# A change to a kernel

A Trainium2 kernel in raw Bass for eight cores. Each change is traced through the code before it is run; then its result is given, and at the end why.

## The inputs

From the reference program:

~~~python
D_MODEL = 1024
BATCH = 8
SEQ = 2048
DEPTH = 2
N_MIXERS = 2
N_LAYERS_A = (DEPTH + 1) // 2
N_LAYERS_B = DEPTH // 2
D_CONV = D_MODEL
CONV_WIDTH = 31
HEAD_DIM = 64
N_HEADS_B = D_MODEL // HEAD_DIM
D_ATTN = N_HEADS_B * HEAD_DIM
DILATED_GROUPS = ((128, 1), (512, 4), (2048, 16))
N_GROUPS = len(DILATED_GROUPS)
BLOCK = 128
IN_COLS_B = N_GROUPS * 3 * D_ATTN + D_ATTN
NORM_EPS = 1e-6
NEG_INF = -1e30
def setup_inputs(seed: int = 0) -> dict:
    key = jax.random.key(seed)
    ks = jax.random.split(key, 16)
    f32 = jnp.float32
    nrm = lambda k, shape, s: jax.random.normal(k, shape, f32) * s
    return {
        "x": nrm(ks[0], (BATCH, SEQ, D_MODEL), 1.0),
        "c": nrm(ks[1], (BATCH, D_MODEL), 1.0),
        "norm_g": 1.0 + nrm(ks[2], (DEPTH, D_MODEL), 0.05),
        "ada_w": nrm(ks[3], (DEPTH, D_MODEL, 3 * D_MODEL), D_MODEL ** -0.5),
        "ada_b": nrm(ks[4], (DEPTH, 3 * D_MODEL), 0.02),
        "a_w_in": nrm(ks[5], (N_LAYERS_A, D_MODEL, 3 * D_CONV), D_MODEL ** -0.5),
        "a_conv_w": nrm(ks[6], (N_LAYERS_A, CONV_WIDTH, D_CONV), CONV_WIDTH ** -0.5),
        "a_conv_b": nrm(ks[7], (N_LAYERS_A, D_CONV), 0.02),
        "a_ln_g": 1.0 + nrm(ks[8], (N_LAYERS_A, D_CONV), 0.05),
        "a_ln_b": nrm(ks[9], (N_LAYERS_A, D_CONV), 0.02),
        "a_w_out": nrm(ks[10], (N_LAYERS_A, D_CONV, D_MODEL), D_CONV ** -0.5),
        "b_w_in": nrm(ks[11], (N_LAYERS_B, D_MODEL, IN_COLS_B), D_MODEL ** -0.5),
        "b_q_norm": 1.0 + nrm(ks[12], (N_LAYERS_B, N_GROUPS, HEAD_DIM), 0.05),
        "b_k_norm": 1.0 + nrm(ks[13], (N_LAYERS_B, N_GROUPS, HEAD_DIM), 0.05),
        "b_w_out": nrm(ks[14], (N_LAYERS_B, D_ATTN, D_MODEL), D_ATTN ** -0.5),
    }
~~~

## The kernel

This version passes the check below. Parts that the changes do not touch are left out, as marked.

~~~python
import numpy as np
import concourse.bass as bass
import concourse.mybir as mybir
from concourse.bass_utils import run_bass_kernel_spmd
F32 = mybir.dt.float32
BF16 = mybir.dt.bfloat16
AF = mybir.ActivationFunctionType
ALU = mybir.AluOpType
S = 2048
D = 1024
NT = 16
DILS = (1, 4, 16)
EPS = 1e-6
KW = 31
NVEC = 48 + 8 + 8 + 128 + 9
V_NG = (0, 8)
V_SHB = (16, 32)
V_SCB = (24, 40)
V_LNG, V_LNB = 48, 56
V_CONVB = 64
V_QG = 192
V_KG = V_QG + 6
SEMS = (
    "vecs_in", "cT_in", "cst_in", "consts_set", "silu_c", "sc2h", "screp", "gq8",
    "mod_mm", "modT", "modA", "later_mm", "gate",
    "ss", "std", "rstd_x", "xn_pool", "xn_dve", "hT_tr", "hT_raw", "hT_act", "hT_dve",
    "ag_mm", "sig", "u", "taps_pool", "taps_dve", "conv_mm", "c", "c_moved", "csq", "s1_mm", "s2_mm", "s1", "s2",
    "mu", "mu2", "var", "lnvar", "rstd_c", "nmr",
    "z0_mm", "sz0", "cn", "cnm", "sn", "uz", "wo0_in", "out_mm", "og", "x_add",
    "v_ones", "item_mm", "sq", "nrm_mm", "ln_q", "rstd_q", "qk", "vt", "turn_mm", "v",
    "sz1", "s_mm", "pexp", "pmask", "pv_mm", "ln_den", "rden", "onum", "uT", "wo1_in",
)
class Arena:
    def __init__(self, nc, nbytes):
        self.nbytes = nbytes
        self.t = nc.alloc_sbuf_tensor("arena", [128, nbytes // 4], F32)
        self.tb = self.t.bitcast(BF16)
        self.off = 0
        self.limit = nbytes
    def reset(self, off=0):
        self.off = off
    def alloc(self, shape, dtype):
        n = 1
        for s_ in shape:
            n *= s_
        esz = 4 if dtype == F32 else 2
        nb = (n * esz + 31) // 32 * 32
        o = self.off
        self.off += nb
        assert self.off <= self.limit, f"arena overflow {self.off} > {self.limit}"
        if dtype == F32:
            ap = self.t[:, o // 4: o // 4 + n]
        else:
            ap = self.tb[:, o // 2: o // 2 + n]
        if len(shape) == 2:
            return ap.rearrange("p (a b) -> p a b", a=shape[0])
        if len(shape) == 3:
            return ap.rearrange("p (a b c) -> p a b c", a=shape[0], b=shape[1])
        return ap
def rem(q):
    return q // 4 + 4 * (q % 4)
CONV_LAG = 9
READ_AT = {4 * _cc + 5: _cc for _cc in range(8)}
Z_AHEAD, OUT_LAG, TURN_LAG = 6, 9, 22
TAIL = TURN_LAG + 8 * 2 + 5
LAST_TURN = 4
LATER = [(0, 2, j) for j in range(4)] + [(1, part, j) for part in range(3) for j in range(4)]
LATER_Z = {n: k for k, n in enumerate((1, 3, 5, 7, 8, 10, 11, 13, 14, 16, 17, 19))}
LATER_1 = {n: k + 12 for k, n in enumerate((4, 6, 8, 10))}
GATES_BEFORE = [0]
for _l, _part, _j in LATER:
    GATES_BEFORE.append(GATES_BEFORE[-1] + (1 if _part == 2 else 0))
LAG = 13
ITEMS = [(kind, 0, r) for r in range(4) for kind in "qkv"]
# ... lines 75 to 77 left out
NI = len(ITEMS)
def count_before(kinds):
    n = [0]
    for kind, _, _ in ITEMS:
        n.append(n[-1] + (1 if kind in kinds else 0))
    return n
QK_BEFORE, Z_BEFORE = count_before("qk"), count_before("z")
TURN0 = 17
V_ORDER = sorted([(TURN0 + k4, 1, 0, k4) for k4 in range(4)]
                 + [(i, 0, g, r) for i, (kind, g, r) in enumerate(ITEMS) if kind == "v" and g > 0])
V_DONE = {(g, b4): n + 1 for n, (_, _, g, b4) in enumerate(V_ORDER)}
WTILES = [(0, "q"), (0, "k"), (0, "v"), (0, "z"), (1, "q"), (1, "k"), (1, "v"), (2, "q"), (2, "k"), (2, "v")]
WT = {t: i for i, t in enumerate(WTILES)}
WT_LAST = [max(i for i, (kind, g, _) in enumerate(ITEMS) if (g, kind) == t) for t in WTILES]
PACKS = []
for _h in range(2):
    for _p in range(8):
        PACKS.append((_h, 0, None, [(kb, 256 if kb < 15 else 128, 256 * (kb % 2)) for kb in (2 * _p, 2 * _p + 1)]))
for _r in range(4):
    for _h in range(2):
# ... lines 98 to 100 left out
NP = len(PACKS)
NP0 = 16
NU = 6 * 4
NREG = 3
STEPS = 8 * NI + LAG + 4
NEARLY = 5
FIRST_OUT = STEPS - 2 * NEARLY + 1
def item_at(t):
    return divmod(t, NI) if 0 <= t < 8 * NI else None
def pack_at(a):
    return divmod(a, NP) if 0 <= a < 8 * NP else None
def build():
    nc = bass.Bass("TRN2", target_bir_lowering=False, dynamic_dma_scratch_size=4096)
    sem = {n: nc.alloc_semaphore(n) for n in SEMS}
    xy_moved = [nc.alloc_semaphore(f"xy_moved{i}") for i in range(NT)]
    gbias_in = [nc.alloc_semaphore(f"gbias_in{i}") for i in range(4)]
    ada_in = [nc.alloc_semaphore(f"ada_in{i}") for i in range(2)]
    later_in = [nc.alloc_semaphore(f"later_in{i}") for i in range(2)]
    w0s_in = [nc.alloc_semaphore(f"w0s_in{i}") for i in range(2)]
    w0z_in = [nc.alloc_semaphore(f"w0z_in{i}") for i in range(8)]
    u_moved = [nc.alloc_semaphore(f"u_moved{i}") for i in range(4)]
    uph_in = [nc.alloc_semaphore(f"uph_in{i}") for i in range(2)]
    c_out = [nc.alloc_semaphore(f"c_out{i}") for i in range(4)]
    taps_in = [nc.alloc_semaphore(f"taps_in{i}") for i in range(2)]
    st_out = nc.alloc_semaphore("st_out")
    st_in = [nc.alloc_semaphore(f"st_in{i}") for i in range(4)]
    em_in = [nc.alloc_semaphore(f"em_in{i}") for i in range(2)]
    w1_in = [nc.alloc_semaphore(f"w1_in{i}") for i in range(len(WTILES))]
    uT_out = [nc.alloc_semaphore(f"uT_out{i}") for i in range(4)]
    uT_in = [nc.alloc_semaphore(f"uT_in{i}") for i in range(7)]
    def dram(name, shape, kind="ExternalInput"):
        return nc.dram_tensor(name, list(shape), F32, kind=kind).ap()
    x_d = dram("x", [S, D])
    cT_d = dram("cT", [128, 8])
    vecs_d = dram("vecs", [128, NVEC])
    gateb_d = dram("gateb", [1, 2 * D])
    adaw_d = dram("ada_w", [24, 128, 2 * D])
    w0_d = dram("w0", [8, 128, 2 * D])
    w0z_d = dram("w0z", [8, 128, D])
    taps_d = dram("taps", [8, 128, 16 * 3 * 16])
    wo0_d = dram("wo0", [D, D])
# ... lines 142 to 146 left out
    uT_d = nc.dram_tensor("uT_keep", [7, 128, S], BF16, kind="Internal").ap()
    u_d = nc.dram_tensor("conv_in", [8, 16, 128, 128], BF16, kind="Internal").ap()
    c_d = nc.dram_tensor("conv_out", [8, 128, 16, 128], BF16, kind="Internal").ap()
    st_d = nc.dram_tensor("conv_stats", [2, S], F32, kind="Internal").ap()
    x_c = x_d.rearrange("(i r) d -> r i d", r=16)
    y_c = y_d.rearrange("(i r) d -> r i d", r=16)
    xs = nc.alloc_sbuf_tensor("xs", [128, NT, D], F32)
    hT = nc.alloc_sbuf_tensor("hT", [128, 8, S], BF16)
    cst = nc.alloc_sbuf_tensor("cstb", [128, 392], BF16)
    ident = cst[:, 0:128]
    bdones = cst[:, 128:256]
    class_sum = cst[:, 256:384]
    pick = cst[:, 384:392]
    ones_f = nc.alloc_sbuf_tensor("ones_f", [128, 128], F32)
    vecs = nc.alloc_sbuf_tensor("vecs_s", [128, NVEC], F32)
    cT = nc.alloc_sbuf_tensor("cTs", [128, 8], F32)
    sc2 = nc.alloc_sbuf_tensor("sc2", [128, 8, 2], F32)
    sc2h_t = nc.alloc_sbuf_tensor("sc2h", [128, 8, 2], BF16)
    modT = nc.alloc_sbuf_tensor("modT", [128, 2, 16], F32)
    modA = nc.alloc_sbuf_tensor("modA", [128, 2, 8], F32)
    gate_rep = nc.alloc_sbuf_tensor("gate_rep", [128, 2, D], F32)
    ss = nc.alloc_sbuf_tensor("ss", [128, NT], F32)
    rs = nc.alloc_sbuf_tensor("rs", [128, NT], F32)
    gq8 = nc.alloc_sbuf_tensor("gq8", [128, 6], F32)
    epsb = nc.alloc_sbuf_tensor("epsb", [128, 1], F32)
    banks = [nc.alloc_psum_tensor(f"bank{i}", [128, 512], F32) for i in range(8)]
    bankb = [b.bitcast(BF16) for b in banks]
    ar = Arena(nc, (nc.sbuf_bytes_remaining - 64) // 32 * 32)
# ... lines 175 to 182 left out
    ar.limit = top
    ar.reset()
    xn0 = [ar.alloc([4, D], BF16) for _ in range(2)]
    sc2h = sc2h_t[:, :, :]
    adaslot = [[ar.alloc([8, 256], BF16) for _ in range(4)] for _ in range(2)]
    ar.reset()
    cTb = ar.alloc([8, S], BF16)
    zsl0 = [ar.alloc([8, 128], BF16) for _ in range(8)]
    mark0 = ar.off
    cph = ar.alloc([16, 128], BF16)
    csq = [ar.alloc([512], BF16) for _ in range(4)]
    wsl = [ar.alloc([8, 256], BF16) for _ in range(2)]
    ub = ar.alloc([16, 128], BF16)
    uph = [ar.alloc([16, 128], BF16) for _ in range(2)]
    taps = [ar.alloc([48, 16], BF16) for _ in range(2)]
    tapm = [ar.alloc([24, 16, 8], BF16) for _ in range(3)]
    sig = [ar.alloc([512], F32) for _ in range(2)]
    ar.reset(mark0)
    xn1 = ar.alloc([4, D], BF16)
    sqx = ar.alloc([D], BF16)
    S1 = ar.alloc([S], F32)
    S2 = ar.alloc([S], F32)
    t1 = ar.alloc([512], F32)
    og0 = ar.alloc([512], F32)
    t2 = [ar.alloc([512], F32) for _ in range(2)]
    st = t2[0].rearrange("p (a i) -> p a i", a=4)
    szt = [ar.alloc([512], BF16) for _ in range(4)]
    wo0s = ar.alloc([8, D], BF16)
    ar.reset()
    q0 = [ar.alloc([S], BF16) for _ in range(2)]
    k0 = ar.alloc([S], BF16)
    VT = ar.alloc([S], BF16)
    sqt = [ar.alloc([512], BF16) for _ in range(2)]
    sdt = [ar.alloc([512], F32) for _ in range(2)]
    qr = {(g, h): ar.alloc([NREG, 512], BF16) for g in (1, 2) for h in range(2)}
    kr = {g: ar.alloc([NREG, 512], BF16) for g in (1, 2)}
    w1sl = w1sl + [ar.alloc([8, 128], BF16) for _ in range(4)]
    assert ar.off <= mark0
    ar.reset(mark0)
    P0 = [ar.alloc([31 * 128], BF16) for _ in range(2)]
    uT = ar.alloc([S], BF16)
    Vt = [ar.alloc([16, 192], BF16) for _ in range(3)]
    Em = [ar.alloc([6, 256], BF16), top_em1]
    w1sl = w1sl + [ar.alloc([8, 128], BF16) for _ in range(2)]
    sz1 = gate_rep[:, 0, :].bitcast(BF16)
    PT_all = ar.alloc([4, 512], BF16)
    PT = [PT_all[:, i, :] for i in range(4)]
# ... lines 230 to 235 left out
    def sp_program(e):
        e.dma_start(out=vecs[:, :], in_=vecs_d).then_inc(sem["vecs_in"], 16)
        e.dma_start(out=cT[:, :], in_=cT_d).then_inc(sem["cT_in"], 16)
        for tt in range(NT):
            e.dma_start(out=xs[:, tt, :], in_=x_c[rem(tt)]).then_inc(xy_moved[tt], 16)
        for n in range(32 + CONV_LAG):
            cc, r = divmod(n, 4)
# ... lines 243 to 247 left out
            if co >= 0:
                e.wait_ge(sem["c"], 4 * co + j + 1)
                e.dma_start(out=c_d[co][:, 4 * j:4 * j + 4, :], in_=cph[:, 4 * j:4 * j + 4, :]).then_inc(c_out[j], 16)
            if n in (16, 18, 20, 22):
                l, half = divmod((n - 16) // 2, 2)
                e.dma_start(out=gate_rep[:, l, half * 512:half * 512 + 512],
                            in_=gateb_d[0:1, l * D + half * 512:l * D + half * 512 + 512].broadcast_to([128, 512])
                            ).then_inc(gbias_in[2 * l + half], 16)
            cb = READ_AT.get(n)
            if cb is not None:
                if cb >= 2:
                    e.wait_ge(sem["conv_mm"], 4 * (cb - 1))
                for k in range(4):
                    e.wait_ge(u_moved[k], 16 * (cb + 1))
                e.dma_start(out=uph[cb % 2][:, :, :], in_=u_d[cb].rearrange("q (a g) i -> (q a) g i", a=8)
                            ).then_inc(uph_in[cb % 2], 16)
        e.wait_ge(sem["rstd_c"], 1)
        e.wait_ge(sem["nmr"], 1)
        for k in range(2):
            e.dma_start(out=st_d[k].rearrange("(q i) -> q i", i=128), in_=st[0:128:8, 2 * k + 1, :]).then_inc(st_out, 16)
        e.wait_ge(st_out, 32)
        for r in range(4):
            for k, S_ in ((0, S2), (1, S1)):
                e.dma_start(out=S_[:, r * 512:(r + 1) * 512],
                            in_=st_d[k:k + 1, r * 512:(r + 1) * 512].broadcast_to([128, 512])).then_inc(st_in[r], 16)
        for hp in range(7):
            for r in range(4):
                e.wait_ge(sem["uT"], 8 * hp + 2 * r + 2)
                e.dma_start(out=uT_d[hp][:, r * 512:(r + 1) * 512], in_=uT[:, r * 512:(r + 1) * 512]).then_inc(uT_out[r], 16)
        e.wait_ge(sem["item_mm"], 8 * NI)
        for r in range(4):
            e.wait_ge(uT_out[r], 112)
        for hp in range(7):
            e.dma_start(out=hT[:, hp, :], in_=uT_d[hp]).then_inc(uT_in[hp], 16)
        for tt in range(NT):
            e.wait_ge(sem["x_add"], 32 + 2 * (tt + 1))
            e.dma_start(out=y_c[rem(tt)], in_=xs[:, tt, :]).then_inc(xy_moved[tt], 16)
        for tt in range(NT):
            e.wait_ge(xy_moved[tt], 32)
    def pe_program(e):
        hold = {b: None for b in range(8)}
        def take(b, s_, n):
            if hold[b] is not None:
                e.wait_ge(*hold[b])
            hold[b] = (sem[s_], n)
        def columns(slot, b, o):
            for blk in range(2):
                for dc in range(8):
                    mm = e.matmul(banks[b][:, o + 2 * blk:o + 2 * blk + 2], lhsT=slot[:, dc, 128 * blk:128 * blk + 128],
                                  rhs=sc2h[:, dc, :], start=(dc == 0), stop=(dc == 7))
            return mm
        def modulation(part):
            e.wait_ge(ada_in[part], 64)
            if part == 0:
                e.wait_ge(sem["sc2h"], 1)
            take(part, "modT", part + 1)
            for j in range(4):
                mm = columns(adaslot[part][j], part, 4 * j)
            mm.then_inc(sem["mod_mm"], 1)
        def later(k, b):
            l, part, j = LATER[k]
            e.wait_ge(later_in[k % 2], 16 * (k // 2 + 1))
            if part < 2:
                take(b, "modT", 2 + k - GATES_BEFORE[k] + 1)
                mm = columns(laterslot[k % 2 + 2 * (k // 12)], b, 0)
            else:
                if k == 0:
                    e.wait_ge(sem["screp"], 8)
                take(b, "gate", GATES_BEFORE[k] + 1)
                for dc in range(8):
                    mm = e.matmul(banks[b][:, 0:256], lhsT=screp[:, dc, :], rhs=laterslot[k % 2 + 2 * (k // 12)][:, dc, :],
# ... lines 319 to 363 left out
        def conv_tile(m):
            cc, j = divmod(m, 4)
            if j == 0:
                e.wait_ge(uph_in[cc % 2], 16 * (cc // 2 + 1))
            if m % 4 == 0:
                e.wait_ge(sem["taps_dve"], 2 * (m // 4 + 1))
            elif m % 4 == 2:
                e.wait_ge(sem["taps_pool"], m // 4 + 1)
            b = 4 + m % 2
            take(b, "c", m + 1)
            for k in range(4):
                g, o = 4 * j + k, 128 * k
                for shift in range(3):
                    mm = e.matmul(banks[b][:, o + shift:o + 128],
                                  lhsT=tapm[m // 2 % 3][:, 3 * (g % 8) + shift, :, :].rearrange("p a c -> p (a c)"),
                                  rhs=uph[cc % 2][:, g, 0:128 - shift], start=(shift == 0), stop=(shift == 2))
            mm.then_inc(sem["conv_mm"], 1)
        def conv_stats(m):
            e.wait_ge(sem["c"], m + 1)
            e.matmul(banks[6][:, :], lhsT=class_sum, rhs=cph[:, 4 * (m % 4):4 * (m % 4) + 4, :],
                     start=(m == 0), stop=(m == 31)).then_inc(sem["s1_mm"], 1)
            e.wait_ge(sem["csq"], m + 1)
            e.matmul(banks[7][:, :], lhsT=class_sum, rhs=csq[m % 4][:, :],
                     start=(m == 0), stop=(m == 31)).then_inc(sem["s2_mm"], 1)
        def z_tile(n):
            t4, cc = divmod(n, 8)
            if t4 == 0:
                e.wait_ge(w0z_in[cc], 16)
            take(n % 4, "sz0", n + 1)
            for dc in range(8):
                mm = e.matmul(banks[n % 4][:, :], lhsT=zsl0[cc][:, dc, :], rhs=hT[:, dc, t4 * 512:(t4 + 1) * 512],
                              start=(dc == 0), stop=(dc == 7))
            mm.then_inc(sem["z0_mm"], 1)
        def out_tile0(n):
            t4, tt = n // 8, n // 2
            if n % 8 == 0:
                e.wait_ge(sem["uz"], 8 * (t4 + 1))
            if n == 0:
                e.wait_ge(sem["wo0_in"], 128)
            pb = 4 + n % 2
            take(pb, "og", n + 1)
            for kc in range(8):
                mm = e.matmul(banks[pb][:, :], lhsT=cTb[:, kc, tt * 128:(tt + 1) * 128],
                              rhs=wo0s[:, kc, (n % 2) * 512:(n % 2 + 1) * 512], start=(kc == 0), stop=(kc == 7))
            mm.then_inc(sem["out_mm"], 1)
        for n in range(32 + CONV_LAG + 1):
            if n == CONV_LAG + 1:
                take(6, "s1", 1)
                take(7, "s2", 1)
            if n < 32:
                ag_tile(n)
            elif n < 36:
                z_tile(n - 32)
            if 0 <= n - CONV_LAG < 32:
                conv_tile(n - CONV_LAG)
            if n - CONV_LAG - 1 >= 0:
                conv_stats(n - CONV_LAG - 1)
        for n in range(4, 8):
            z_tile(n)
        for n in range(TAIL):
            if 0 <= n - OUT_LAG < 32:
                out_tile0(n - OUT_LAG)
            if 8 <= n + Z_AHEAD < 32:
                z_tile(n + Z_AHEAD)
            if n in LATER_Z:
                later(LATER_Z[n], 6 + LATER_Z[n] % 2)
            t4, k = divmod(n - TURN_LAG, 8)
            if 0 <= t4 < 3 and k < 4:
                transposes(1, t4, xn1, (2 * k, 2 * k + 1))
        def norm_sum(t):
            hp, it = divmod(t, NI)
            n = 24 * hp + QK_BEFORE[it]
            e.wait_ge(sem["sq"], n + 1)
            take(4, "ln_q", n + 1)
            e.matmul(banks[4][:, :], lhsT=bdones, rhs=sqt[n % 2][:, :], start=True, stop=True).then_inc(sem["nrm_mm"], 1)
        def has_norm(t):
            at = item_at(t)
            return at is not None and ITEMS[at[1]][0] in "qk"
        def project(t):
            hp, it = divmod(t, NI)
            kind, g, r = ITEMS[it]
            w = w1sl[WT[(g, kind)]]
            if it == 0 or (g, kind) not in [(g_, k_) for k_, g_, _ in ITEMS[:it]]:
                e.wait_ge(w1_in[WT[(g, kind)]], 16 * (hp + 1))
            if hp == 0 and it < 12:
                e.wait_ge(sem["hT_act"], 8 + 4 * (r + 1))
                e.wait_ge(sem["hT_dve"], 24 + 4 * (r + 1))
            b = it % 4
            if kind == "v" and g > 0:
                take(b, "v", 12 * hp + V_DONE[g, r])
                for blk in range(4):
                    first, last, by = (128 * blk, 128 * blk + 128, 1) if g == 1 else (blk, 512, 4)
                    for dc in range(8):
                        mm = e.matmul(banks[b][:, blk * 128:(blk + 1) * 128],
                                      lhsT=hT[:, dc, 512 * r + first:512 * r + last:by], rhs=w[:, dc, :],
                                      start=(dc == 0), stop=(dc == 7))
                    if blk == 2 and has_norm(t - 1):
                        norm_sum(t - 1)
            else:
                if kind == "v":
                    take(b, "vt", 4 * hp + r + 1)
                elif kind == "z":
                    take(b, "sz1", 4 * hp + Z_BEFORE[it] + 1)
                else:
                    take(b, "qk", 24 * hp + QK_BEFORE[it] + 1)
                for dc in range(8):
                    mm = e.matmul(banks[b][:, :], lhsT=w[:, dc, :], rhs=hT[:, dc, r * 512:(r + 1) * 512],
# ... lines 471 to 474 left out
        def turn(hp, k4):
            e.wait_ge(sem["vt"], 4 * hp + 4)
            b = 6 + k4 % 2
            take(b, "v", 12 * hp + V_DONE[0, k4])
            for i in range(4):
                o = (4 * k4 + i) * 128
                mm = e.transpose(out=bankb[b][:, i * 128:(i + 1) * 128], in_=VT[:, o:o + 128], identity=ident)
            mm.then_inc(sem["turn_mm"], 1)
# ... lines 483 to 498 left out
        def values(hp, a):
# ... lines 500 to 514 left out
            for kb, ncol, off in jobs:
                j = kb % 4
                out = bank[:, 128 * j:128 * j + ncol] if g == 1 else bank[:, j:512:4]
                mm = e.matmul(out, lhsT=Vt[g][:, kb, 64 * h:64 * h + 128], rhs=PT[n % 4][:, off:off + ncol],
                              start=False, stop=False, skip_group_check=True)
            mm.then_inc(sem["pv_mm"], 1)
        def out_part(n, heads):
            tt, half = divmod(n, 2)
            for kc in heads:
                src = hT[:, kc, :] if kc < 7 else uT
                mm = e.matmul(banks[n % 8][:, :], lhsT=src[:, 512 * (tt // 4) + tt % 4:512 * (tt // 4 + 1):4],
                              rhs=wo1s[kc][:, half * 512:(half + 1) * 512], start=(kc == 0), stop=(kc == 7))
            return mm
        def out_nearly(n):
            if n == 0:
                for kc in range(7):
                    e.wait_ge(uT_in[kc], 16)
                e.wait_ge(sem["wo1_in"], 128)
            take(n % 8, "og", 32 + n + 1)
            out_part(n, range(7))
        for t in range(STEPS):
# ... lines 536 to 543 left out
            at = pack_at(t - LAG - 2)
            if at and at[1] >= NP0:
                values(*at)
            if item_at(t) and 0 <= t % NI - TURN0 < 4:
                turn(t // NI, t % NI - TURN0)
            k, odd = divmod(t - FIRST_OUT, 2)
            if 0 <= k < NEARLY and not odd:
                out_nearly(k)
        e.wait_ge(sem["uT"], 64)
        for n in range(32):
            if n < NEARLY:
                mm = out_part(n, (7,))
            else:
                take(n % 8, "og", 32 + n + 1)
                mm = out_part(n, range(8))
            mm.then_inc(sem["out_mm"], 1)
    def act_program(e):
        def norm_square(l, tt, xnb):
            if l == 0:
                e.wait_ge(xy_moved[tt], 16)
            else:
                e.wait_ge(sem["x_add"], 2 * (tt + 1))
                if tt > 0:
                    e.wait_ge(sem["ss"], 16 + tt)
            e.activation(out=xnb, in_=xs[:, tt, :], func=AF.Square, accum_out=ss[:, tt:tt + 1]).then_inc(sem["ss"], 1)
        def norm_root(l, tg):
            ni = 4 * l + tg
            e.wait_ge(sem["ss"], 4 * (ni + 1))
            if ni == 0:
                e.wait_ge(sem["consts_set"], 2)
            e.activation(out=ss[:, tg * 4:tg * 4 + 4], in_=ss[:, tg * 4:tg * 4 + 4], func=AF.Sqrt,
                         scale=1.0 / D, bias=epsb[:, 0:1]).then_inc(sem["std"], 1)
        def norm_stats(tg, xnb):
            if tg >= 2:
                e.wait_ge(sem["hT_tr"], 8 * (tg - 1))
            for j in range(4):
                norm_square(0, 4 * tg + j, xnb[:, j, :])
            norm_root(0, tg)
        def hT_evict(tg, c):
            e.wait_ge(sem["hT_tr"], 32 + 8 * tg + c + 1)
            if tg == 0 and c == 0:
                e.wait_ge(sem["modA"], 2)
            e.activation(out=hT[:, c, tg * 512:(tg + 1) * 512], in_=banks[6 + c % 2][:, :], func=AF.Identity,
                         scale=modA[:, 1, c:c + 1], bias=modT[:, 1, c:c + 1]).then_inc(sem["hT_act"], 1)
        e.wait_ge(sem["cT_in"], 16)
        e.activation(out=sc2[:, :, 0], in_=cT[:, :], func=AF.Silu).then_inc(sem["silu_c"], 1)
        e.activation(out=sc2[:, :, 1], in_=cT[:, :], func=AF.Silu).then_inc(sem["silu_c"], 1)
        for tg in range(4):
            norm_stats(tg, xn0[tg % 2])
        def hT_scale(tg):
            if tg == 0:
                e.wait_ge(sem["modA"], 1)
            for c in (0, 4):
                dst = hT[:, c, tg * 512:(tg + 1) * 512]
                e.wait_ge(sem["hT_raw"], 8 * tg + c + 1)
                e.activation(out=dst, in_=dst, func=AF.Identity,
                             scale=modA[:, 0, c:c + 1], bias=modT[:, 0, c:c + 1]).then_inc(sem["hT_act"], 1)
        def rows_back(cc):
            for j in range(4):
                e.wait_ge(c_out[j], 16 * (cc + 1))
            e.dma_start(out=cTb[:, cc, :].rearrange("p (q i) -> p q i", q=16),
                        in_=c_d[cc].rearrange("(q a) g i -> (a g) q i", a=8)).then_inc(sem["c_moved"], 16)
        hT_scale(0)
        e.wait_ge(sem["vecs_in"], 16)
        for n in range(32 + CONV_LAG):
            if n < 3:
                hT_scale(n + 1)
            if n < 32:
                e.wait_ge(sem["ag_mm"], n + 1)
                if n >= 2:
                    e.wait_ge(sem["u"], n - 1)
                e.activation(out=sig[n % 2][:, :], in_=banks[2 + n % 2][:, :], func=AF.Sigmoid).then_inc(sem["sig"], 1)
            m = n - CONV_LAG
            if m >= 0:
                e.wait_ge(sem["c"], m + 1)
                if m >= 4:
                    e.wait_ge(sem["s2_mm"], m - 3)
                e.activation(out=csq[m % 4][:, :], in_=cph[:, 4 * (m % 4):4 * (m % 4) + 4, :].rearrange("p g i -> p (g i)"),
                             func=AF.Square).then_inc(sem["csq"], 1)
                if m >= 6 and m % 4 == 2:
                    rows_back(m // 4 - 1)
        def silu_z(n):
            e.wait_ge(sem["z0_mm"], n + 1)
            if n == 0:
                e.wait_ge(sem["conv_mm"], 32)
            if n >= 4:
                e.wait_ge(sem["uz"], n - 3)
            e.activation(out=szt[n % 4][:, :], in_=banks[n % 4][:, :], func=AF.Silu).then_inc(sem["sz0"], 1)
        def silu_c(n):
            cc = n % 8
            e.wait_ge(sem["cnm"], n + 1)
            e.activation(out=t2[n % 2][:, :], in_=t2[n % 2][:, :], func=AF.Silu,
                         scale=vecs[:, V_LNG + cc:V_LNG + cc + 1],
                         bias=vecs[:, V_LNB + cc:V_LNB + cc + 1]).then_inc(sem["sn"], 1)
        e.wait_ge(sem["var"], 1)
        e.activation(out=st[:, 1, :], in_=st[:, 1, :], func=AF.Ln, bias=epsb[:, 0:1], scale=1.0).then_inc(sem["lnvar"], 1)
        e.wait_ge(sem["lnvar"], 1)
        e.activation(out=st[:, 1, :], in_=st[:, 1, :], func=AF.Exp, scale=-0.5).then_inc(sem["rstd_c"], 1)
        rows_back(7)
        for n in range(4):
            silu_z(n)
        for n in range(TAIL):
            if n < 32:
                silu_c(n)
            if n >= 1 and n + 3 < 32:
                silu_z(n + 3)
            m = n - OUT_LAG - 2
            if 0 <= m < 32 and m % 2 == 0:
                norm_square(1, m // 2, sqx)
                if m % 8 == 6:
# ... lines 654 to 658 left out
        def rstd(hp, it):
            n = 24 * hp + QK_BEFORE[it]
            e.wait_ge(sem["nrm_mm"], n + 1)
            if n >= 2:
                e.wait_ge(sem["qk"], n - 1)
            e.activation(out=sdt[n % 2][:, :], in_=banks[4][:, :], func=AF.Ln,
                         scale=1.0 / 64, bias=epsb[:, 0:1]).then_inc(sem["ln_q"], 1)
            e.wait_ge(sem["ln_q"], n + 1)
            e.activation(out=sdt[n % 2][:, :], in_=sdt[n % 2][:, :], func=AF.Exp, scale=-0.5).then_inc(sem["rstd_q"], 1)
        def square(t, hp, it):
            n = 24 * hp + QK_BEFORE[it]
            e.wait_ge(sem["item_mm"], t + 1)
            if n >= 2:
                e.wait_ge(sem["nrm_mm"], n - 1)
            e.activation(out=sqt[n % 2][:, :], in_=banks[it % 4][:, :], func=AF.Square).then_inc(sem["sq"], 1)
        def gate(t, hp, r):
            e.wait_ge(sem["item_mm"], t + 1)
            if hp > 0 and r == 0:
                e.wait_ge(sem["uT"], 8 * hp)
            e.activation(out=sz1[:, r * 512:(r + 1) * 512], in_=banks[t % 4][:, :], func=AF.Silu).then_inc(sem["sz1"], 1)
        def exp_scores(hp, a):
# ... lines 680 to 686 left out
            else:
                n = NU * hp + a - NP0
                dst = PT[n % 4][:, 0:tot]
                if n >= 4:
                    e.wait_ge(sem["pv_mm"], n - 3)
            e.activation(out=dst, in_=banks[5][:, 0:tot], func=AF.Exp).then_inc(sem["pexp"], 1)
        def denominators(hp, a):
            h, g, r, jobs = PACKS[a]
            u = 8 * hp + 2 * r + h
            nlo, dlo = 64 * h, 64 - 64 * h
            e.wait_ge(sem["pv_mm"], NU * hp + a - NP0 + 1)
            if u >= 2:
                e.wait_ge(sem["onum"], u - 1)
            e.activation(out=rd[nlo:nlo + 64, :], in_=banks[6 + u % 2][dlo:dlo + 64, :], func=AF.Ln).then_inc(sem["ln_den"], 1)
            e.wait_ge(sem["ln_den"], u + 1)
            e.activation(out=rd[nlo:nlo + 64, :], in_=rd[nlo:nlo + 64, :], func=AF.Exp, scale=-1.0).then_inc(sem["rden"], 1)
# ... lines 703 to 724 left out
    def dve_program(e):
        def norm_rstd(l, tg, xnb):
# ... lines 727 to 729 left out
            if l == 0 or tg == 3:
                e.wait_ge(sem["rstd_x"], ni + 1)
                for j in (1, 3):
                    tt = tg * 4 + j
                    if l == 0:
                        e.wait_ge(xy_moved[tt], 16)
                    else:
                        e.wait_ge(sem["hT_tr"], 56)
                    e.tensor_scalar(out=xnb[:, j, :], in0=xs[:, tt, :], scalar1=rs[:, tt:tt + 1], scalar2=1.0,
                                    op0=ALU.mult, op1=ALU.mult).then_inc(sem["xn_dve"], 1)
        def modulation_gain(l):
            e.wait_ge(sem["modT"], (2, 10)[l])
            e.scalar_tensor_tensor(out=modA[:, l, :], in0=modT[:, l, 8:16], scalar=1.0, in1=vecs[:, V_NG[l]:V_NG[l] + 8],
                                   op0=ALU.add, op1=ALU.mult).then_inc(sem["modA"], 1)
        def modulation(part):
            e.wait_ge(sem["mod_mm"], part + 1)
            v = (V_SHB, V_SCB)[part][0]
            e.tensor_tensor(out=modT[:, 0, part * 8:(part + 1) * 8], in0=banks[part][:, 0:16:2],
                            in1=vecs[:, v:v + 8], op=ALU.add).then_inc(sem["modT"], 1)
# ... lines 749 to 765 left out
        for dc in range(8):
            e.tensor_scalar(out=screp[:, dc, :], in0=ones_f[:, :], scalar1=sc2[:, dc, 0:1],
                            scalar2=None, op0=ALU.mult).then_inc(sem["screp"], 1)
        e.wait_ge(sem["vecs_in"], 16)
        e.tensor_scalar(out=gq8[:, :], in0=vecs[:, V_QG:V_QG + 6], scalar1=0.125, scalar2=None,
                        op0=ALU.mult).then_inc(sem["gq8"], 1)
        def hT_evict(tg):
            for c in range(8):
                e.wait_ge(sem["hT_tr"], 8 * tg + c + 1)
                e.tensor_copy(out=hT[:, c, tg * 512:(tg + 1) * 512], in_=bankb[4 + c % 4][:, 0:512]
                              ).then_inc(sem["hT_raw"], 1)
        def hT_scale(tg):
            for c in (1, 2, 3, 5, 6, 7):
                dst = hT[:, c, tg * 512:(tg + 1) * 512]
                e.wait_ge(sem["hT_raw"], 8 * tg + c + 1)
                e.tensor_scalar(out=dst, in0=dst, scalar1=modA[:, 0, c:c + 1], scalar2=modT[:, 0, c:c + 1],
                                op0=ALU.mult, op1=ALU.add).then_inc(sem["hT_dve"], 1)
        for tg in range(4):
            norm_rstd(0, tg, xn0[tg % 2])
# ... lines 785 to 790 left out
        def tap_matrix(k, part):
            cc = k // 2
            if part == 0:
                e.wait_ge(taps_in[cc % 2], 16 * (cc // 2 + 1))
                if k == 0:
                    e.wait_ge(sem["cst_in"], 16)
                if k >= 3:
                    e.wait_ge(sem["conv_mm"], 2 * (k - 2))
            rows = taps[cc % 2][:, 12 * part:12 * part + 12, :].rearrange("p a q -> p (a q)")
            e.tensor_tensor(out=tapm[k % 3][:, 12 * part:12 * part + 12, :, :].rearrange("p a q c -> p (a q) c"),
                            in0=rows[:, :, None].broadcast_to([128, 192, 8]),
                            in1=pick[:, None, :].broadcast_to([128, 192, 8]), op=ALU.mult).then_inc(sem["taps_dve"], 1)
        for n in range(32 + CONV_LAG):
            if n < 3:
                hT_scale(n + 1)
            if n < 32:
# ... lines 807 to 810 left out
                e.tensor_tensor(out=ub[:, 4 * r:4 * r + 4, :].rearrange("p q i -> p (q i)"), in0=banks[n % 2][:, :],
                                in1=sig[n % 2][:, :], op=ALU.mult).then_inc(sem["u"], 1)
            m = n - CONV_LAG
            if m >= 0:
# ... lines 815 to 821 left out
                e.tensor_tensor(out=cph[:, 4 * j:4 * j + 4, :], in0=banks[4 + m % 2][:, :].rearrange("p (g i) -> p g i", g=4),
                                in1=bias[:, :, None].broadcast_to([128, 4, 128]), op=ALU.add).then_inc(sem["c"], 1)
            k, part = divmod(n - 5, 4)
            if n >= 5 and k < 8 and part < 2:
                tap_matrix(2 * k, part)
        for k, b in ((0, 6), (1, 7)):
            e.wait_ge(sem[("s1_mm", "s2_mm")[k]], 32)
            if k == 0:
                e.wait_ge(sem["conv_mm"], 32)
            e.tensor_reduce(out=st[:, k, :], in_=banks[b][:, :].rearrange("p (s i) -> p i s", s=4),
                            axis=mybir.AxisListType.X, op=ALU.add).then_inc(sem[("s1", "s2")[k]], 1)
        e.wait_ge(sem["s1"], 1)
        e.tensor_scalar(out=st[:, 0, :], in0=st[:, 0, :], scalar1=1.0 / D, scalar2=None, op0=ALU.mult).then_inc(sem["mu"], 1)
        e.wait_ge(sem["mu"], 1)
        e.tensor_tensor(out=st[:, 2, :], in0=st[:, 0, :], in1=st[:, 0, :], op=ALU.mult).then_inc(sem["mu2"], 1)
        e.wait_ge(sem["mu2"], 1)
        e.wait_ge(sem["s2"], 1)
        e.scalar_tensor_tensor(out=st[:, 1, :], in0=st[:, 1, :], scalar=1.0 / D, in1=st[:, 2, :],
                               op0=ALU.mult, op1=ALU.subtract).then_inc(sem["var"], 1)
        e.wait_ge(sem["rstd_c"], 1)
        e.scalar_tensor_tensor(out=st[:, 3, :], in0=st[:, 0, :], scalar=-1.0, in1=st[:, 1, :],
                               op0=ALU.mult, op1=ALU.mult).then_inc(sem["nmr"], 1)
        def normalised(n):
            t4, cc = divmod(n, 8)
            cols = slice(t4 * 512, (t4 + 1) * 512)
            if cc == 0:
                e.wait_ge(st_in[t4], 32)
            if n == 0:
                e.wait_ge(sem["c_moved"], 128)
            if n >= 1:
                e.wait_ge(sem["cnm"], n)
            e.tensor_tensor(out=t1[:, :], in0=cTb[:, cc, cols], in1=S2[:, cols], op=ALU.mult).then_inc(sem["cn"], 1)
        def normalised_sum(n):
            cols = slice(n // 8 * 512, (n // 8 + 1) * 512)
            e.wait_ge(sem["cn"], n + 1)
            if n >= 2:
                e.wait_ge(sem["uz"], n - 1)
            e.tensor_tensor(out=t2[n % 2][:, :], in0=t1[:, :], in1=S1[:, cols], op=ALU.add).then_inc(sem["cnm"], 1)
        def gate_product(n):
            t4, cc = divmod(n, 8)
            e.wait_ge(sem["sn"], n + 1)
            e.wait_ge(sem["sz0"], n + 1)
            e.tensor_tensor(out=cTb[:, cc, t4 * 512:(t4 + 1) * 512], in0=t2[n % 2][:, :], in1=szt[n % 4][:, :],
                            op=ALU.mult).then_inc(sem["uz"], 1)
        def hT_evict1(tg, c):
            e.wait_ge(sem["hT_tr"], 32 + 8 * tg + c + 1)
            if tg == 0 and c == 1:
                e.wait_ge(sem["modA"], 2)
            e.tensor_scalar(out=hT[:, c, tg * 512:(tg + 1) * 512], in0=banks[6 + c % 2][:, :],
                            scalar1=modA[:, 1, c:c + 1], scalar2=modT[:, 1, c:c + 1],
                            op0=ALU.mult, op1=ALU.add).then_inc(sem["hT_dve"], 1)
        def gated_out(n):
            half = n % 2
            e.wait_ge(sem["out_mm"], n + 1)
            if n == 0:
                e.wait_ge(sem["gate"], 4)
            else:
                e.wait_ge(sem["x_add"], n)
            e.tensor_tensor(out=og0[:, :], in0=banks[4 + n % 2][:, :],
                            in1=gate_rep[:, 0, half * 512:(half + 1) * 512], op=ALU.mult).then_inc(sem["og"], 1)
        def residual(n):
            tt, half = divmod(n, 2)
            e.wait_ge(sem["og"], n + 1)
            e.tensor_tensor(out=xs[:, tt, half * 512:(half + 1) * 512], in0=og0[:, :],
                            in1=xs[:, tt, half * 512:(half + 1) * 512], op=ALU.add).then_inc(sem["x_add"], 1)
        for n in range(TAIL):
            m = n - OUT_LAG
# ... lines 889 to 906 left out
        def block_order(ap, r):
            return ap.rearrange("p (b r l) -> p r b l", r=4, l=32)[:, r]
        def scale(t, hp, it):
# ... lines 910 to 924 left out
            def place(whole, ring):
                if g == 0:
                    return block_order(whole, r)
                dst = ring[:, (4 * hp + r) % NREG, :]
                return dst if g == 1 else dst.rearrange("p (j i) -> p j i", j=4)
            if kind == "k":
                e.scalar_tensor_tensor(out=place(k0, kr.get(g)), in0=i0, scalar=vecs[:, V_KG + g:V_KG + g + 1], in1=i1,
                                       op0=ALU.mult, op1=ALU.mult).then_inc(sem["qk"], 1)
            else:
                e.scalar_tensor_tensor(out=place(q0[0], qr.get((g, 0))), in0=i0, scalar=gq8[:, g:g + 1], in1=i1,
                                       op0=ALU.mult, op1=ALU.mult)
                e.scalar_tensor_tensor(out=place(q0[1], qr.get((g, 1))), in0=i0, scalar=gq8[:, 3 + g:4 + g], in1=i1,
                                       op0=ALU.mult, op1=ALU.mult).then_inc(sem["qk"], 1)
        def vt_tile(t, hp, r):
            e.wait_ge(sem["item_mm"], t + 1)
            if hp > 0:
                e.wait_ge(sem["turn_mm"], 4 * hp)
            e.tensor_copy(out=block_order(VT, r), in_=banks[t % 4][:, :].rearrange("p (b l) -> p b l", l=32)
                          ).then_inc(sem["vt"], 1)
        def keep_values(src, hp, g, r):
            if hp > 0:
                e.wait_ge(sem["pv_mm"], NU * (hp - 1) + (NU if g == 0 else 6 * (r + 1)))
            v4 = Vt[g][:, 4 * r:4 * r + 4, :].rearrange("p b (x c) -> p b x c", c=64)[:, :, 0:3:2, :]
            e.tensor_copy(out=v4, in_=src.rearrange("p (b x c) -> p b x c", b=4, x=2)).then_inc(sem["v"], 1)
        def mask(hp, a):
# ... lines 950 to 955 left out
            if g == 2:
                pt = pt.rearrange("p (j c) -> p j c", j=4)
                e.tensor_tensor(out=pt, in0=pt, in1=em[:, None, 0:128].broadcast_to([128, 4, 128]),
                                op=ALU.mult).then_inc(sem["pmask"], 1)
            elif jobs[1][1] == 256:
                pt = pt.rearrange("p (j c) -> p j c", j=2)
                e.tensor_tensor(out=pt, in0=pt, in1=em[:, None, :].broadcast_to([128, 2, 256]),
                                op=ALU.mult).then_inc(sem["pmask"], 1)
            else:
                e.tensor_tensor(out=pt[:, 0:256], in0=pt[:, 0:256], in1=em, op=ALU.mult)
                e.tensor_tensor(out=pt[:, 256:384], in0=pt[:, 256:384], in1=em[:, 0:128],
                                op=ALU.mult).then_inc(sem["pmask"], 1)
        def gated(hp, a):
            h, g, r, jobs = PACKS[a]
# ... lines 970 to 975 left out
            e.tensor_tensor(out=ot[lo:lo + 64, :], in0=banks[6 + u % 2][lo:lo + 64, :], in1=rd[lo:lo + 64, :],
                            op=ALU.mult).then_inc(sem["onum"], 1)
            e.wait_ge(sem["onum"], u + 1)
            if u % 8 == 0:
# ... lines 980 to 982 left out
            e.tensor_tensor(out=uT[lo:lo + 64, cols], in0=ot[lo:lo + 64, :], in1=sz1[lo:lo + 64, cols],
                            op=ALU.mult).then_inc(sem["uT"], 1)
        for t in range(STEPS):
            at = item_at(t - 1)
# ... lines 987 to 1012 left out
        for n in range(33):
            if n < 32:
# ... lines 1015 to 1018 left out
                e.tensor_tensor(out=og1[n % 2][:, :], in0=banks[n % 8][:, :],
                                in1=gate_rep[:, 1, half * 512:(half + 1) * 512], op=ALU.mult).then_inc(sem["og"], 1)
            if n >= 1:
                tt, half = divmod(n - 1, 2)
                e.wait_ge(sem["og"], 32 + n)
                e.tensor_tensor(out=xs[:, tt, half * 512:(half + 1) * 512], in0=og1[(n - 1) % 2][:, :],
                                in1=xs[:, tt, half * 512:(half + 1) * 512], op=ALU.add).then_inc(sem["x_add"], 1)
    def pool_program(e):
        def load_later(k):
            if k >= 2:
                e.wait_ge(sem["later_mm"], k - 1)
            l, part, j = LATER[k]
            e.dma_start(out=laterslot[k % 2 + 2 * (k // 12)], in_=adaw_d[12 * l + 4 * part + j].rearrange("p (c n) -> p c n", c=8)
                        ).then_inc(later_in[k % 2], 16)
        def norm_scale(l, tg, xnb):
            ni = 4 * l + tg
            e.wait_ge(sem["rstd_x"], ni + 1)
            if l == 1 and tg > 0:
                e.wait_ge(sem["hT_tr"], 32 + 8 * tg)
            for j in ((0, 2) if l == 0 or tg == 3 else (0, 1, 2, 3)):
                tt = tg * 4 + j
                if l == 0:
                    e.wait_ge(xy_moved[tt], 16)
                e.tensor_scalar(out=xnb[:, j, :], in0=xs[:, tt, :], scalar1=rs[:, tt:tt + 1], scalar2=1.0,
                                op0=ALU.mult, op1=ALU.mult).then_inc(sem["xn_pool"], 1)
        e.dma_start(out=cst[:, :], in_=cst_d).then_inc(sem["cst_in"], 16)
        e.memset(ones_f[:, :], 1.0).then_inc(sem["consts_set"], 1)
        e.memset(epsb[:, :], EPS).then_inc(sem["consts_set"], 1)
        def load_ada(part):
            for j in range(4):
                e.dma_start(out=adaslot[part][j], in_=adaw_d[4 * part + j].rearrange("p (c n) -> p c n", c=8)
                            ).then_inc(ada_in[part], 16)
        def load_w(cc):
            if cc >= 2:
                e.wait_ge(sem["ag_mm"], 4 * (cc - 1))
            e.dma_start(out=wsl[cc % 2][:, :, :], in_=w0_d[cc].rearrange("p (c n) -> p c n", c=8)).then_inc(w0s_in[cc % 2], 16)
        def load_taps(cc):
            if cc >= 2:
                e.wait_ge(sem["taps_pool"], cc - 1)
                e.wait_ge(sem["taps_dve"], 2 * (cc - 1))
            e.dma_start(out=taps[cc % 2][:, :, :], in_=taps_d[cc].rearrange("p (a b) -> p a b", a=48)).then_inc(taps_in[cc % 2], 16)
        def tap_matrix(k):
            cc = k // 2
            e.wait_ge(taps_in[cc % 2], 16 * (cc // 2 + 1))
            if k == 1:
                e.wait_ge(sem["cst_in"], 16)
            if k >= 3:
                e.wait_ge(sem["conv_mm"], 2 * (k - 2))
            rows = taps[cc % 2][:, 24:48, :].rearrange("p a q -> p (a q)")
            e.tensor_tensor(out=tapm[k % 3][:, :, :, :].rearrange("p a q c -> p (a q) c"),
                            in0=rows[:, :, None].broadcast_to([128, 384, 8]),
                            in1=pick[:, None, :].broadcast_to([128, 384, 8]), op=ALU.mult).then_inc(sem["taps_pool"], 1)
        load_w(0)
        load_taps(0)
# ... lines 1073 to 1075 left out
                load_ada(tg)
        load_w(1)
        load_taps(1)
        for cc in range(8):
            if cc + 2 < 8:
                load_w(cc + 2)
            tap_matrix(2 * cc + 1)
            if cc >= 6:
                load_later(cc - 6)
            if cc + 2 < 8:
                load_taps(cc + 2)
            if cc == 0:
                e.wait_ge(sem["ag_mm"], 1)
            e.dma_start(out=zsl0[cc][:, :, :], in_=w0z_d[cc].rearrange("p (c n) -> p c n", c=8)).then_inc(w0z_in[cc], 16)
        def load_w1(hp, i):
            e.dma_start(out=w1sl[i][:, :, :], in_=w1_d[hp, i].rearrange("p (c n) -> p c n", c=8)).then_inc(w1_in[i], 16)
        e.wait_ge(sem["conv_mm"], 32)
        e.wait_ge(sem["u"], 32)
        e.wait_ge(st_in[0], 32)
        for kc in range(8):
            if kc == 4:
                load_later(2)
                load_later(3)
            e.dma_start(out=wo0s[:, kc, :], in_=wo0_d[kc * 128:(kc + 1) * 128, :]).then_inc(sem["wo0_in"], 16)
        for k in range(4, 12):
            load_later(k)
        e.wait_ge(sem["later_mm"], 12)
        for i in range(4):
            load_w1(0, i)
        for t4 in range(4):
            norm_scale(1, t4, xn1)
        e.wait_ge(sem["x_add"], 32)
        load_later(12)
        load_later(13)
        e.dma_start(out=Em[0][:, :, :], in_=emask_d[0].rearrange("p (a b) -> p a b", a=6)).then_inc(em_in[0], 16)
        for g in range(3):
            e.memset(Vt[g][:, :, 64:128], 1.0).then_inc(sem["v_ones"], 1)
# ... lines 1113 to 1130 left out
        def _(e):
            pe_program(e)
        @block.scalar
        def _(e):
            act_program(e)
        @block.vector
        def _(e):
            dve_program(e)
        @block.gpsimd
        def _(e):
            pool_program(e)
        @block.sync
        def _(e):
            sp_program(e)
    return nc
def _pp(v):
    return np.ascontiguousarray(np.asarray(v, np.float32).reshape(8, 128).T)
def _prep_shared(inp):
# ... lines 1149 to 1157 left out
    vecs[:, V_CONVB:V_CONVB + 128] = np.tile(cb, (16, 1))
# ... lines 1159 to 1185 left out
    cst[:, 384:392] = np.tile(np.eye(8, dtype=np.float32), (16, 1))
# ... lines 1187 to 1209 left out
def _get_nc():
    if "nc" not in _cache:
        _cache["nc"] = build()
    return _cache["nc"]
# ... lines 1214 to 1227 left out
~~~

## The check

Each version is built for the chip and then run in the instruction-level simulator with its race detector on. The run must end, and the outputs must be finite and agree with the reference within bounds. A version can fail by a data race, a semaphore race, a deadlock, NaN or inf, wrong values, a read of memory that it has not written, or a refusal by the build. The simulator fills memory that was never written with NaN and refuses most reads of bytes that still belong to an earlier tile.

## Change 1, to the kernel above

~~~diff
--- before.py
+++ after.py
@@ -25,7 +25,7 @@
     "mod_mm", "modT", "modA", "later_mm", "gate",
     "ss", "std", "rstd_x", "xn_pool", "xn_dve", "hT_tr", "hT_raw", "hT_act", "hT_dve",
     "ag_mm", "sig", "u", "taps_pool", "taps_dve", "conv_mm", "c", "c_moved", "csq", "s1_mm", "s2_mm", "s1", "s2",
-    "mu", "mu2", "var", "lnvar", "rstd_c", "nmr",
+    "mu", "mu2", "var", "lnvar", "rstd_c", "nmr", "row_set", "spread_mm", "spread",
     "z0_mm", "sz0", "cn", "cnm", "sn", "uz", "wo0_in", "out_mm", "og", "x_add",
     "v_ones", "item_mm", "sq", "nrm_mm", "ln_q", "rstd_q", "qk", "vt", "turn_mm", "v",
     "sz1", "s_mm", "pexp", "pmask", "pv_mm", "ln_den", "rden", "onum", "uT", "wo1_in",
@@ -120,6 +120,7 @@
     w0z_in = [nc.alloc_semaphore(f"w0z_in{i}") for i in range(8)]
     u_moved = [nc.alloc_semaphore(f"u_moved{i}") for i in range(4)]
     uph_in = [nc.alloc_semaphore(f"uph_in{i}") for i in range(2)]
+    last_moved = nc.alloc_semaphore("last_moved")
     c_out = [nc.alloc_semaphore(f"c_out{i}") for i in range(4)]
     taps_in = [nc.alloc_semaphore(f"taps_in{i}") for i in range(2)]
     st_out = nc.alloc_semaphore("st_out")
@@ -266,7 +267,7 @@
         for k in range(2):
             e.dma_start(out=st_d[k].rearrange("(q i) -> q i", i=128), in_=st[0:128:8, 2 * k + 1, :]).then_inc(st_out, 16)
         e.wait_ge(st_out, 32)
-        for r in range(4):
+        for r in range(1, 4):
             for k, S_ in ((0, S2), (1, S1)):
                 e.dma_start(out=S_[:, r * 512:(r + 1) * 512],
                             in_=st_d[k:k + 1, r * 512:(r + 1) * 512].broadcast_to([128, 512])).then_inc(st_in[r], 16)
@@ -418,6 +419,11 @@
                 conv_tile(n - CONV_LAG)
             if n - CONV_LAG - 1 >= 0:
                 conv_stats(n - CONV_LAG - 1)
+        for k in range(2):
+            e.wait_ge(sem["row_set"], k + 1)
+            take(6 + k, "spread", k + 1)
+            e.matmul(banks[6 + k][:, :], lhsT=ones_f[:, :], rhs=(t1, og0)[k][:, :], start=True, stop=True
+                     ).then_inc(sem["spread_mm"], 1)
         for n in range(4, 8):
             z_tile(n)
         for n in range(TAIL):
@@ -602,7 +608,8 @@
             for j in range(4):
                 e.wait_ge(c_out[j], 16 * (cc + 1))
             e.dma_start(out=cTb[:, cc, :].rearrange("p (q i) -> p q i", q=16),
-                        in_=c_d[cc].rearrange("(q a) g i -> (a g) q i", a=8)).then_inc(sem["c_moved"], 16)
+                        in_=c_d[cc].rearrange("(q a) g i -> (a g) q i", a=8)
+                        ).then_inc(sem["c_moved"] if cc < 7 else last_moved, 16)
         hT_scale(0)
         e.wait_ge(sem["vecs_in"], 16)
         for n in range(32 + CONV_LAG):
@@ -838,16 +845,28 @@
         e.wait_ge(sem["s2"], 1)
         e.scalar_tensor_tensor(out=st[:, 1, :], in0=st[:, 1, :], scalar=1.0 / D, in1=st[:, 2, :],
                                op0=ALU.mult, op1=ALU.subtract).then_inc(sem["var"], 1)
+        def class_rows(k, row, dst):
+            e.tensor_tensor(out=dst.rearrange("p (q i) -> p q i", q=4), in0=st[:, row:row + 1, :].broadcast_to([128, 4, 128]),
+                            in1=ident[:, 0:32:8][:, :, None].broadcast_to([128, 4, 128]), op=ALU.mult).then_inc(sem["row_set"], 1)
         e.wait_ge(sem["rstd_c"], 1)
+        class_rows(0, 1, t1)
         e.scalar_tensor_tensor(out=st[:, 3, :], in0=st[:, 0, :], scalar=-1.0, in1=st[:, 1, :],
                                op0=ALU.mult, op1=ALU.mult).then_inc(sem["nmr"], 1)
+        e.wait_ge(sem["nmr"], 1)
+        class_rows(1, 3, og0)
+        for k, S_ in ((0, S2), (1, S1)):
+            e.wait_ge(sem["spread_mm"], k + 1)
+            e.tensor_copy(out=S_[:, 0:512], in_=banks[6 + k][:, :]).then_inc(sem["spread"], 1)
         def normalised(n):
             t4, cc = divmod(n, 8)
             cols = slice(t4 * 512, (t4 + 1) * 512)
-            if cc == 0:
+            if cc == 0 and t4 > 0:
                 e.wait_ge(st_in[t4], 32)
             if n == 0:
-                e.wait_ge(sem["c_moved"], 128)
+                e.wait_ge(sem["spread"], 2)
+                e.wait_ge(sem["c_moved"], 112)
+            if n == 7:
+                e.wait_ge(last_moved, 16)
             if n >= 1:
                 e.wait_ge(sem["cnm"], n)
             e.tensor_tensor(out=t1[:, :], in0=cTb[:, cc, cols], in1=S2[:, cols], op=ALU.mult).then_inc(sem["cn"], 1)
@@ -1091,7 +1110,7 @@
             e.dma_start(out=w1sl[i][:, :, :], in_=w1_d[hp, i].rearrange("p (c n) -> p c n", c=8)).then_inc(w1_in[i], 16)
         e.wait_ge(sem["conv_mm"], 32)
         e.wait_ge(sem["u"], 32)
-        e.wait_ge(st_in[0], 32)
+        e.wait_ge(sem["spread"], 2)
         for kc in range(8):
             if kc == 4:
                 load_later(2)
~~~

### Trace

**Step 1. The diff, hunk by hunk.**
- H1: adds semaphores `row_set`, `spread_mm`, `spread`.
- H2: adds the DMA semaphore `last_moved`.
- H3: SP's read-back of `st_d` into `S2`/`S1` now runs for r = 1..3, so `st_in[0]` is never incremented.
- H4: PE gains two fp32 matmuls, `ones_f` by `t1` into bank 6 and by `og0` into bank 7.
- H5: ACT's `rows_back(7)` increments `last_moved`; cc 0..6 keep `c_moved`.
- H6: DVE gains `class_rows` (writes `t1`, `og0`) and two copies from banks 6 and 7 into `S2[:, 0:512]` and `S1[:, 0:512]`. The waits in `normalised` change.
- H7: Pool waits `spread` ≥ 2 in place of `st_in[0]` ≥ 32.

**Step 2. H1 and H2: names and totals.** -style count only: `SEMS` holds roughly 80 names and the lists add about 75; the change adds four more. Every new name is incremented: `row_set` twice, `spread_mm` twice, `spread` twice, `last_moved` by 16 once.

**Step 3. H6 values.** The old path sent `st[0:128:8, 2*k+1, :]` to `st_d[k]`, so column 128q + i of S2 came from partition 8q, row 1. `class_rows` computes dst[p, q, i] = st[p, row, i] · ident[p, 8q], q = 0..3, since `ident[:, 0:32:8]` is columns 0, 8, 16, 24. Only p = 8q survives. The all-ones stationary operand sums over p and puts st[8q, row, i] on every partition. Row 1 goes to S2 and row 3 to S1, matching k = 0 and 1 of the old loop. The fill of `ident` lies in `_prep_shared`, partly left out; the name is used as the identity in `e.transpose(..., identity=ident)`.

**Step 4. H4 and H6: operand legality.** The matmul is fp32 on both sides, with K = 128, M = 128, N = 512: one full 2 KiB bank. The `class_rows` inputs both start at partition 0, so the different-quadrant hang in the Trainium skill's VectorE page does not arise. The copies take one PSUM input and write SBUF. `ident` is ready: DVE's `tap_matrix` waited `cst_in` ≥ 16 at k = 0. `ones_f` is read by DVE in the `screp` loop long before `row_set`; the exact wait is in left-out lines, but ACT's `norm_root` waits `consts_set` ≥ 2, and its later increments feed DVE.

**Step 5. H4: banks 6 and 7.** At n = CONV_LAG + 1, `take(6, "s1", 1)` and `take(7, "s2", 1)` leave those holds. The new `take(6 + k, "spread", k + 1)` first waits s1 ≥ 1 (k = 0) or s2 ≥ 1 (k = 1), so the reductions have finished reading. `start=True` opens a new group after the statistics groups ended. Later users such as `later(LATER_Z[n], 6 + ...)` call `take`, which waits spread ≥ 1 or 2, after the copies. No bank conflict here.

**Step 6. H4: deadlock?** PE waits row_set 1, which needs rstd_c; that needs ACT's Ln and Exp, which need `var`, which needs s1_mm/s2_mm 32. All of those matmuls precede the new wait on PE. ACT's `rows_back(7)` comes after rstd_c and needs only `c_out`. DVE waits spread_mm 1 and 2 after issuing both `class_rows`, so PE can serve both. Pool's `spread` wait follows. No cycle.

**Step 7. H6: early writes over the old layout.** Bytes after mark0, first layout: cph 0–4096, csq to 8192, wsl to 16384, ub to 20480, uph to 28672, taps to 31744, tapm to 50176, sig to 54272. Second layout: xn1 to 8192, sqx to 10240, S1 to 18432, S2 to 26624, t1 to 28672, og0 to 30720, t2[0] to 32768, t2[1] to 34816, szt to 38912, wo0s to 55296.
- `t1` lies on uph[1]. Its last reader is the cc = 7 convolution; DVE waited `conv_mm` ≥ 32.
- `og0` lies on taps[0] and taps[1]. Their readers feed `taps_dve` and `taps_pool`, which PE waits for before conv tiles 28 and 30, and so `conv_mm` 32 covers them.
- `S2[:, 0:512]` is bytes 18432–20480, inside ub. The DMAs out of ub are covered: SP waited `u_moved[k]` ≥ 128 before loading uph for cb = 7, and conv 28..31 needs that load.
- `S1[:, 0:512]` is 10240–12288, inside wsl[0]; its PE reads precede the later matmuls, and MATMULs complete in program order.

**Step 8. H5 and the new DMA counts.** In the loop `rows_back` runs at m = 6, 10, ..., 30, giving cc 0..6: 7 × 16 = 112, all required for the wait. `normalised(7)` is the first reader of `cTb[:, 7, :]`, and it waits `last_moved` ≥ 16. `gate_product(0..6)` write other chunks of cTb. Clean.

**Step 9. H6: same-engine order.** `class_rows(0, 1, t1)` follows rstd_c; `class_rows(1, 3, og0)` follows the added `nmr` wait. `normalised(0)` rewrites `t1` only after spread ≥ 2, and each copy waited for its `spread_mm`, so PE's read of `t1` has ended. The same wait lets the S2 and S1 copies land before they are read.

**Step 10. H6: what else did the removed wait cover?** The old first wait was `st_in[0]` ≥ 32. SP issues the `st_in` loads only after `e.wait_ge(st_out, 32)`, so that wait also said that both DMAs reading `st` had finished. The declaration is `st = t2[0].rearrange("p (a i) -> p a i", a=4)`: `st` is the whole of `t2[0]`, bytes 30720–32768.

`normalised_sum(0)` writes `out=t2[n % 2][:, :]`, which is t2[0], all 512 columns. Its waits are cn ≥ 1, and for n < 2 no `uz` wait. Before it, DVE has waited spread 2 and c_moved 112. Does either imply `st_out` 32? `spread` comes from DVE after `spread_mm`, from PE after `row_set`, from DVE itself. `c_moved` comes from ACT's DMAs, gated by `c_out` 16·(cc+1), all before the statistics. SP starts the `st_out` DMAs only after `nmr`, and nothing that DVE waits on is produced after them on SP. The first `st_in` wait is now at n = 8, eight trips too late.

So SP's DMAs read `st[0:128:8, 1, :]` and `st[0:128:8, 3, :]` while DVE's `normalised_sum(0)`, and then ACT's in-place `silu_c(0)` (gated only by `cnm` 1), may overwrite those bytes. The DMA page gives the completion semaphore as the only ordering a kernel author has, and DVE does not wait on it. Lines 889–906, which call these functions, are left out; the printed bodies hold no `st_out` wait.

**Step 11. H3 and H7, the rest.** S columns 512..2047 still wait `st_in[1..3]` ≥ 32 at n = 8, 16, 24. Pool's `wo0s` (38912–55296) overlaps tapm and sig, covered by conv_mm 32 and u 32. It does not touch `st`, so the new `spread` wait costs nothing there.

**Step 12. Weighing.** Values, banks, counts and progress hold. One fault remains: the reads of `st` into `st_d` are unordered with the write of `t2[0]` by `normalised_sum(0)`, since the dropped `st_in[0]` wait was its only guard. The missing order exists on every schedule, even where the DMA would end in time, so the race detector is expected to report it, before any wrong value in later columns can matter. The forecast is a data race.

Verdict before the run: it fails with a data race (chance of passing: 5 in 100).

### Result

The version failed with a data race.

~~~text
RaceCondition: Single-core race (core 0)
WRITE(arena) without proper synchronization with prior op READ(arena) that updates st_out to 16, but this WRITE only waited on st_out >= 0. The prior op is SDMA packets on HWDGE queue of SP (qSPDynamicHW) engines 0,1,2,3,4,5,6,7,8,9,10,11,12,13,14,15 (#94 on engine 0).
Prior Instruction I-18328 :  SP DMACopy out=[dt.float32@conv_stats_set:[[128, 16], [1, 128]]] in=[dt.float32@arena_set+20096:[[231808, 16], [1, 128]]] queue=qSPDynamicHW mode=Copy oob_is_err=True cce_op=AluOpType.bypass single_packet=False ant_dge_precooked=False  update:S[st_out]+=16
Current Instruction I-14987 : DVE TensorTensor out=[dt.float32@arena_set+19968:[[28976, 128], [1, 512]]] in=[dt.float32@arena_set+18944:[[28976, 128], [1, 512]], dt.float32@arena_set+14848:[[28976, 128], [1, 512]]] op=AluOpType.add  update:S[cnm]++1
~~~

## Trying a fix

Step 10 found it. The prior op, I-18328, is an SP store from `st` that raises `st_out`. The current DVE add, I-14987, which updates `cnm`, is `normalised_sum(0)` writing `t2[0]`, with `st_out` >= 0 observed. It needs both stores complete: `st_out` 32.

~~~diff
--- before.py
+++ after.py
@@ -873,4 +873,6 @@
         def normalised_sum(n):
             cols = slice(n // 8 * 512, (n // 8 + 1) * 512)
+            if n == 0:
+                e.wait_ge(st_out, 32)
             e.wait_ge(sem["cn"], n + 1)
             if n >= 2:
~~~

The wait for `st_out` 32 counts both stores in full, so it orders their reads before the write of `t2[0]`, and `cnm` carries that order to ACT's `silu_c(0)`. SP needs only `rstd_c` and `nmr`, both produced earlier, so no cycle forms. `t2[1]` lies outside `st`. The early copies into `S1` and `S2` precede the reported add without a report. Left-out lines remain the main risk. Chance of passing: 92 in 100.

The patched version passed the check.

The pass confirms that the `st_out` wait cures the fault; the patched version was not run on a chip. The first sum now comes after both stores, while `normalised(0)` is not held by the new wait; the read-back already stood behind `st_out` 32 on SP. The forecast's "SP needs only `rstd_c` and `nmr`" is too narrow: SP first leaves its loop, which waits on `c`, `u_moved` and `conv_mm`. Those come earlier too, so no cycle forms.

## Why change 1 failed

The deciding rule, a DMA's bytes are free at its full semaphore count and an intermediate count does not show it, is the one that the Trainium skill's DMA page gives. Before the change, `e.wait_ge(st_in[0], 32)` protected the bytes of `st` indirectly, because SP issued those loads behind `e.wait_ge(st_out, 32)`. The hazard is real on a chip too: a late read would send wrong statistics to columns 512 to 2047. Whether the timing hits it was not run.

The trace in hindsight. The forecast was right, and step 10 decided it. It also foresaw `silu_c(0)`, which the message does not report; the patched version orders that write too, through `cnm`.

One count is off: step 2 has "roughly 80 names", but `SEMS` prints 71 before the change and 74 after. The four new semaphores fit all the same: the version built and ran. The byte layout of step 7 recounts correctly.

The pass of the patched version, which keeps the new matmuls and `last_moved`, bears out steps 5, 6 and 8 in the simulator. Steps 3 and 4 rested partly on left-out lines for `ident` and `ones_f`; the outputs of that run agree with them.

To carry over. When a DMA round trip is partly replaced by an on-chip path and a wait on its last semaphore is removed, list what that wait proved indirectly, including that earlier DMAs had finished reading a source whose bytes are aliased by the next buffer written.
